# A change to a kernel

A Trainium2 kernel in Tile for eight cores. Each change is traced through the code before it is run; then its result is given, and at the end why.

## The inputs

From the reference program:

~~~python
D_MODEL = 1024
BATCH = 1
SEQ = 512
DEPTH = 1
N_META = 16
CHUNK = 64
N_PAD = CHUNK - N_META
GLA_HEADS = 4
GLA_DK = 128
GLA_DV = 256
GLA_KEY = GLA_HEADS * GLA_DK
GLA_VAL = GLA_HEADS * GLA_DV
GATE_RANK = 16
GATE_TAU = 16.0
SSM_WIDTH = D_MODEL
SSM_GROUP = 16
SSM_GROUPS = SSM_WIDTH // SSM_GROUP
SSM_STATE = 64
D_FF = 4 * D_MODEL
EPS = 1e-6
Q_END = GLA_KEY
K_END = Q_END + GLA_KEY
V_END = K_END + GLA_VAL
R_END = V_END + GLA_VAL
A_END = R_END + GATE_RANK
U_END = A_END + SSM_WIDTH
G1_END = U_END + D_MODEL
IN_WIDTH = G1_END + D_MODEL
kernel_name = "hybrid_gla_s5_gated_block"
~~~

The reference program's inputs, by name, type and shape, before any split over the cores:

~~~text
x: bfloat16 [1, 512, 1024]
meta_tokens: bfloat16 [16, 1024]
g_mix_pre: bfloat16 [1, 1024]
w_in: bfloat16 [1, 1024, 6160]
w_gate_up: bfloat16 [1, 16, 512]
b_gate: bfloat16 [1, 512]
gla_norm_g: bfloat16 [1, 4, 256]
w_o_gla: bfloat16 [1, 1024, 1024]
a_re: bfloat16 [1, 64, 64]
a_im: bfloat16 [1, 64, 64]
log_step: bfloat16 [1, 64]
b_re: bfloat16 [1, 64, 64, 16]
b_im: bfloat16 [1, 64, 64, 16]
c_re: bfloat16 [1, 64, 16, 64]
c_im: bfloat16 [1, 64, 16, 64]
d_skip: bfloat16 [1, 1024]
w_glu: bfloat16 [1, 1024, 2048]
b_glu: bfloat16 [1, 2048]
w_out: bfloat16 [1, 1024, 1024]
g_mix_post: bfloat16 [1, 1024]
g_ffn_pre: bfloat16 [1, 1024]
w_ff1: bfloat16 [1, 1024, 4096]
w_ff2: bfloat16 [1, 4096, 1024]
g_ffn_post: bfloat16 [1, 1024]
~~~

## The kernel

This version passes the check below. Parts that the changes do not touch are left out, as marked.

~~~python
import math
import concourse.bass as bass
from concourse import mybir
P = 128
GROUPS = [list(range(8))]
ALL = ("core_a", "core_b", "hbm")
PAIR = ("core_a", "core_b")
def input_shard_spec():
    return {
        "x": (None, ALL, None),
        "w_gate_up": (None, None, PAIR),
        "b_gate": (None, PAIR),
        "gla_norm_g": (None, PAIR, "hbm"),
        "a_re": (None, ALL, None),
        "a_im": (None, ALL, None),
        "log_step": (None, ALL),
        "b_re": (None, ALL, None, None),
        "b_im": (None, ALL, None, None),
        "c_re": (None, ALL, None, None),
        "c_im": (None, ALL, None, None),
        "d_skip": (None, ALL),
        "w_ff1": (None, None, ALL),
        "w_ff2": (None, ALL, None),
    }
def kernel(tc, ins, outs):
    nc = tc.nc
    bf = mybir.dt.bfloat16
    f32 = mybir.dt.float32
    u16 = mybir.dt.uint16
    A = mybir.AluOpType
    AF = mybir.ActivationFunctionType
    X = mybir.AxisListType.X
    out = outs[0]
    V, S, G, T, SP = nc.vector, nc.scalar, nc.gpsimd, nc.tensor, nc.sync
    EPS = 1e-6
    TWO_PI = 2.0 * math.pi * (1.0 - 2.0e-7)
    MAGIC = 12582912.0
    pid = SP.partition_id()
    head = pid // 2
    odd = pid % 2
    with tc.sbuf_pool(name="sb", bufs=1) as pool, tc.psum_pool(name="ps", bufs=8) as pp:
        cnt = [0]
        def sb(shape, dt, name, tag=None):
            return pool.tile(shape, dt, name=name, tag=tag or name)
        def ps(shape=(P, 512), dt=f32, name=None):
            cnt[0] += 1
            return pp.tile(list(shape), dt, name=name or f"ps{cnt[0]}", tag="bank")
        ms_ctx = tc.manual_schedule(engines={mybir.EngineType.Activation, mybir.EngineType.DVE, mybir.EngineType.PE, mybir.EngineType.Pool, mybir.EngineType.SP})
        ms_ctx.__enter__()
        S.preload_act_table_set("natural_log_exp_and_others")
        def after(inst, dep, why):
            tc.add_manual_dep(inst.ins, dep.ins.name,
                              mybir.DependencyInfo(mybir.DependencyClass.Sync, mybir.DependencyReason.DATA), reason=why)
        xo = sb([80, 1024], bf, "xo")
        SP.dma_start(out=xo[0:64], in_=ins["x"][0])
        SP.dma_start(out=xo[64:80], in_=ins["meta_tokens"][:, :])
        prm = sb([32, P], bf, "prm")
        prm2 = sb([20, P], bf, "prm2")
        S.dma_start(out=prm[24:32], in_=ins["g_mix_pre"][0].rearrange("(k p) -> k p", p=P))
        S.dma_start(out=prm[0:8].rearrange("g (f n) -> g f n", f=2), in_=ins["a_re"][0].unsqueeze(1).broadcast_to([8, 2, 64]))
        S.dma_start(out=prm[8:16].rearrange("g (f n) -> g f n", f=2), in_=ins["a_im"][0].unsqueeze(1).broadcast_to([8, 2, 64]))
# ... lines 62 to 64 left out
        ident = sb([P, P], bf, "ident")
        V.memset(ident[:], 0.0)
        G.affine_select(out=ident[:], in_=ident[:], pattern=[[-1, P]], compare_op=A.not_equal, fill=1.0, base=0, channel_multiplier=1)
        bb2 = sb([P, 2, 8, 16], bf, "bb2")
        bst, bsw = bb2[:, 0], bb2[:, 1]
        cld = sb([P, 2, 2, 64], bf, "cld")
        idx = sb([P, 84], f32, "idx")
        G.iota(idx[:, 0:9], pattern=[[1, 9]], base=0, channel_multiplier=0, allow_small_or_imprecise_dtypes=True)
        G.iota(idx[:, 9:17], pattern=[[-1, 8]], base=7, channel_multiplier=0, allow_small_or_imprecise_dtypes=True)
        G.iota(idx[:, 17:84], pattern=[[1, 67]], base=0, channel_multiplier=0, allow_small_or_imprecise_dtypes=True)
        G.dma_start(out=prm2[16:17], in_=ins["b_gate"][0:1, :])
        G.dma_start(out=prm2[17:18], in_=ins["gla_norm_g"][0])
        def wload(name, start, n):
            t = sb([P, 8, n], bf, name)
            return t, SP.dma_start(out=t[:], in_=ins["w_in"][0, :, bass.ds(start, n)].rearrange("(k p) n -> p k n", p=P))
        wa = sb([P, 8, 16], bf, "wa")
        SP.dma_start(out=wa[:], in_=ins["w_in"][0, :, 3072:3088].rearrange("(k p) n -> p k n", p=P))
        wgu = sb([16, 128], bf, "wgu")
        SP.dma_start(out=wgu[:], in_=ins["w_gate_up"][0])
        SP.dma_start(out=prm2[0:8], in_=ins["g_mix_post"][0].rearrange("(k p) -> k p", p=P))
        SP.dma_start(out=prm2[8:16], in_=ins["g_ffn_pre"][0].rearrange("(k p) -> k p", p=P))
        for i in range(2):
            SP.dma_start(out=prm2[18 + i:19 + i], in_=ins["b_glu"][0:1, bass.ds(pid * 128 + i * 1024, 128)])
        for hf, (n1, n2) in enumerate((("b_re", "b_im"), ("b_im", "b_re"))):
            r = slice(hf * 64, hf * 64 + 64)
            SP.dma_start(out=bb2[r, 0], in_=ins[n1][0].rearrange("g n h -> n g h"))
            SP.dma_start(out=bb2[r, 1], in_=ins[n2][0].rearrange("g n h -> n g h"))
        SP.dma_start(out=cld[:, 0, 0, :], in_=ins["c_re"][0].rearrange("g h n -> (g h) n"))
        SP.dma_start(out=cld[:, 0, 1, :], in_=ins["c_im"][0].rearrange("g h n -> (g h) n"))
        epst = sb([P, 1], f32, "epst")
        V.memset(epst[:], EPS)
        onesf = sb([P, 1], f32, "onesf")
        V.memset(onesf[:], 1.0)
# ... lines 98 to 100 left out
        V.memset(ones[:], 1.0)
        sg = sb([P, 1], f32, "sg")
        V.memset(sg[0:64], -1.0)
        V.memset(sg[64:128], 1.0)
        rst = sb([P, 528], bf, "rst")
        V.memset(rst[:], 1.0)
        V.memset(rst[:, 0:1], 0.0)
        V.memset(rst[:, 16:528].rearrange("p (c t) -> p c t", t=64)[:, :, 0:1], 0.0)
        maskf = sb([P, 64], f32, "maskf")
        V.memset(maskf[:], 1.0)
        ipad = sb([P, 8, 240], bf, "ipad")
        V.memset(ipad[:], 0.0)
        bbpad = sb([P, 8, 240], bf, "bbpad")
        V.memset(bbpad[:], 0.0)
        epad = sb([P, 8, 144], bf, "epad")
        sel = sb([P, 4, 2, P], bf, "sel")
        V.memset(sel[:], 0.0)
        sT = sb([P, 4, P], bf, "sT")
        V.memset(sT[:], 0.0)
        for hf in range(2):
            G.affine_select(out=maskf[hf * 64:hf * 64 + 64], in_=maskf[hf * 64:hf * 64 + 64], pattern=[[1, 64]],
                            compare_op=A.is_ge, fill=0.0, base=0, channel_multiplier=-1)
        mask = sb([P, 4, 64], u16, "mask")
        G.tensor_copy(mask[:], maskf[:].unsqueeze(1).broadcast_to([P, 4, 64]))
        sq = sb([80, 1024], bf, "sq")
        ssx = sb([80, 1], f32, "ssx")
        S.activation(sq[:], xo[:], AF.Square, accum_out=ssx[:])
        S.activation(ssx[:], ssx[:], AF.Ln, scale=1.0 / 1024, bias=epst[0:80])
        S.activation(ssx[:], ssx[:], AF.Exp, scale=-0.5)
        xn = sb([80, 1024], bf, "xn", "sq")
        V.tensor_scalar(xn[:], xo[:], ssx[:], None, op0=A.mult)
        ppm = ps((P, 32), bf)
        T.transpose(ppm[:], prm[:], ident[0:32, 0:32])
        prt = sb([P, 32], f32, "prt")
        V.tensor_copy(prt[:], ppm[:])
        ar, ai, dd, gpre = prt[:, 0:8], prt[:, 8:16], prt[:, 16:24], prt[:, 24:32]
        pt = ps((P, 8, 80), bf)
        for k in range(8):
            T.transpose(pt[:, k, :], xn[:, k * P:(k + 1) * P], ident[0:80, 0:80])
        xs_ = sb([P, 8, 64], bf, "xs_")
        xTm = sb([P, 8, 16], bf, "xTm")
        evx = V.tensor_tensor(out=xs_[:], in0=pt[:, :, 0:64], in1=gpre.unsqueeze(2).broadcast_to([P, 8, 64]), op=A.mult)
        V.tensor_tensor(out=xTm[:], in0=pt[:, :, 64:80], in1=gpre.unsqueeze(2).broadcast_to([P, 8, 16]), op=A.mult)
        xT = sb([P, 8, 8, 64], bf, "xT")
        def proj(w, n0=0, n=P):
            a_ = ps((n, 512))
            for k in range(8):
                T.matmul(a_[:], lhsT=w[:, k, n0:n0 + n], rhs=xT[:, :, k, :], start=(k == 0), stop=(k == 7))
            return a_
        def projm(w, n=P):
            a_ = ps((n, 16))
            for k in range(8):
                T.matmul(a_[:], lhsT=w[:, k, 0:n], rhs=xTm[:, k, :], start=(k == 0), stop=(k == 7))
            return a_
        xTf = xT[:].rearrange("p r k t -> p r (k t)")
        ga = sb([P, 8, 512], bf, "ga")
        orr = sb([P, 8, 2, 64], bf, "orr")
        orf = orr[:].rearrange("p r a t -> p r (a t)")
        zr_ = sb([P, 8, 64], bf, "zr_")
        yr = sb([P, 8, 64], bf, "yr")
        c_a = tc.collective(replica_groups=GROUPS, shared_outs=[xTf, ga[:], orf, zr_[:], yr[:]], sems=5)
        ca = c_a.__enter__()
        def gather(dst, src, i):
            ca.remote_dma_broadcast_einops(dst, src, remote_sem=ca.sems[i], repeat="R p f -> S p R f")
            ca.wait_inc(ca.sems[i], 16, acquire=[dst])
        def a2a(dst, src, i):
            ca.remote_dma_broadcast_einops(dst, src, remote_sem=ca.sems[i], rearrange="R p S f -> S p R f")
            ca.wait_inc(ca.sems[i], 16, acquire=[dst])
        gather(xTf, xs_[:].rearrange("p k t -> p (k t)"), 0)
        wu, ld = wload("wu", pid * 128 + 3088, 128)
        after(ld, evx, "send the rows first")
        wk, _ = wload("wk", head * 128 + 512, 128)
        wq, _ = wload("wq", head * 128, 128)
        wv, _ = wload("wv", pid * 128 + 1024, 128)
        wr, _ = wload("wr", pid * 128 + 2048, 128)
        wzs, _ = wload("wzs", pid * 128 + 5136, 128)
        wzg, _ = wload("wzg", pid * 128 + 4112, 128)
        wglu = []
        for i in (1, 0):
            t = sb([P, 8, 128], bf, f"wglu{i}")
            SP.dma_start(out=t[:], in_=ins["w_glu"][0, :, bass.ds(pid * 128 + i * 1024, 128)].rearrange("(k p) n -> p k n", p=P))
            wglu.append(t)
        gfpost = sb([P, 512], bf, "gfpost")
        for dh in range(2):
            SP.dma_start(out=gfpost[dh * 64:dh * 64 + 64], in_=ins["g_ffn_post"][0:1, dh * 512:(dh + 1) * 512].broadcast_to([64, 512]))
        wo = sb([P, 8, 1024], bf, "wo")
        wout = sb([P, 8, 1024], bf, "wout")
        wf1 = sb([P, 8, 512], bf, "wf1")
        wf2 = [sb([P, 2, 1024], bf, f"wf2{i}") for i in range(2)]
        big = []
        for k in range(0, 8, 2):
            big.append((wo[:, k:k + 2, :], ins["w_o_gla"][0, k * P:(k + 2) * P, :].rearrange("(k p) n -> p k n", p=P)))
        for k in range(0, 8, 2):
            big.append((wout[:, k:k + 2, :], ins["w_out"][0, k * P:(k + 2) * P, :].rearrange("(k p) n -> p k n", p=P)))
        for k in range(0, 8, 4):
            big.append((wf1[:, k:k + 4, :], ins["w_ff1"][0, k * P:(k + 4) * P, :].rearrange("(k p) n -> p k n", p=P)))
        for k in range(0, 4, 2):
            big.append((wf2[k // 2][:], ins["w_ff2"][0, k * P:(k + 2) * P, :].rearrange("(k p) n -> p k n", p=P)))
        prev = []
        def run_loads(n, dep=None):
            for i in range(n):
                o_, i_ = big.pop(0)
                d = SP.dma_start(out=o_, in_=i_)
                if i == 0 and dep is not None:
                    after(d, dep, "exchange first")
                prev.append(d)
                if len(prev) > 2:
                    after(d, prev[-3], "pace weight loads")
        run_loads(5)
        pwt = ps((16, 8, P), bf)
        for k in range(8):
            T.transpose(pwt[:, k, :], wa[:, k, :], ident[:])
        waT = sb([16, 8, P], bf, "waT")
        dt_ = sb([P, 8], f32, "dt_")
        S.activation(dt_[:], ls[:], AF.Exp)
        x1 = sb([P, 8], f32, "adt")
        V.tensor_tensor(out=x1[:], in0=ar, in1=dt_[:], op=A.mult)
        th = sb([P, 8], f32, "th")
        V.scalar_tensor_tensor(out=th[:], in0=ai, scalar=1.0 / (2 * math.pi), in1=dt_[:], op0=A.mult, op1=A.mult)
        magx = sb([P, 8, 17], f32, "magx")
        V.tensor_tensor(out=magx[:], in0=idx[:, 0:17].unsqueeze(1).broadcast_to([P, 8, 17]),
                        in1=x1[:].unsqueeze(2).broadcast_to([P, 8, 17]), op=A.mult)
        V.tensor_copy(waT[:, 0:4], pwt[:, 0:4])
        S.copy(waT[:, 4:8], pwt[:, 4:8])
        S.activation(magx[:], magx[:], AF.Exp)
        S.preload_act_table_set("silu_and_others")
        def frac(dst, src, tmp):
            V.tensor_scalar(tmp, src, MAGIC, -MAGIC, op0=A.add, op1=A.add)
            V.tensor_tensor(out=dst, in0=src, in1=tmp, op=A.subtract)
        t8a = sb([P, 8], f32, "t8a")
        frac(th[:], th[:], t8a[:])
        wg = sb([P, 8, P], bf, "wg")
        pwg = [ps((P, 4, P)) for hf in range(2)]
        for k in range(8):
            T.matmul(pwg[k // 4][:, k % 4, :], lhsT=waT[:, k, :], rhs=wgu[:], start=True, stop=True)
        ang = sb([P, 8, 17], f32, "ang")
        angt = sb([P, 8, 17], f32, "angt")
        th8 = sb([P, 8], f32, "th8")
        V.tensor_scalar(th8[:], th[:], 8.0, None, op0=A.mult)
        V.tensor_tensor(out=ang[:], in0=idx[:, 0:17].unsqueeze(1).broadcast_to([P, 8, 17]),
                        in1=th[:].unsqueeze(2).broadcast_to([P, 8, 17]), op=A.mult)
        V.tensor_scalar(t8a[:], th8[:], MAGIC, -MAGIC, op0=A.add, op1=A.add)
        V.tensor_scalar(angt[:], ang[:], MAGIC, -MAGIC, op0=A.add, op1=A.add)
        V.tensor_tensor(out=th8[:], in0=th8[:], in1=t8a[:], op=A.subtract)
        V.tensor_tensor(out=ang[:], in0=ang[:], in1=angt[:], op=A.subtract)
        V.tensor_copy(wg[:, 0:4, :], pwg[0][:])
        V.scalar_tensor_tensor(out=angt[:], in0=ang[:], scalar=-1.0, in1=ang[:], op0=A.mult, op1=A.max)
# ... lines 248 to 258 left out
        V.tensor_tensor(out=sq2[:], in0=ari, in1=ari, op=A.mult)
        den = sb([P, 8], f32, "den")
        V.tensor_tensor(out=den[:], in0=sq2[:, 0], in1=sq2[:, 1], op=A.add)
        V.reciprocal(den[:], den[:])
        V.tensor_scalar(ang2t[:], ang2[:], MAGIC, -MAGIC, op0=A.add, op1=A.add)
        V.tensor_tensor(out=ang2[:], in0=ang2[:], in1=ang2t[:], op=A.subtract)
        mq = sb([P, 2, 2, 8], f32, "mq")
        V.tensor_tensor(out=mq[:, 0], in0=ari, in1=den[:].unsqueeze(1).broadcast_to([P, 2, 8]), op=A.mult)
        V.tensor_scalar(mq[:, 1, 0], mq[:, 0, 1], sg[:], -1.0, op0=A.mult, op1=A.mult)
        V.tensor_scalar(mq[:, 1, 1], mq[:, 0, 0], sg[:], None, op0=A.mult)
        V.scalar_tensor_tensor(out=ang2t[:], in0=ang2[:], scalar=-1.0, in1=ang2[:], op0=A.mult, op1=A.max)
# ... lines 270 to 278 left out
        d0 = sb([P, 8, 66], f32, "d0")
# ... lines 280 to 296 left out
        V.tensor_tensor(out=pr[:], in0=magx[:], in1=cos1[:], op=A.mult)
        V.tensor_tensor(out=pi[:], in0=magx[:], in1=sin1[:], op=A.mult)
# ... lines 299 to 317 left out
        V.tensor_tensor(out=mq[:], in0=mq[:], in1=zz[:].unsqueeze(1).broadcast_to([P, 2, 2, 8]), op=A.mult)
        V.tensor_scalar(pis[:], pi[:], sg[:], None, op0=A.mult)
        fri = sb([P, 2, 8], f32, "fri")
        V.tensor_tensor(out=fri[:], in0=mq[:, :, 0], in1=mq[:, :, 1], op=A.add)
        def b4a(t, n):
            return t.unsqueeze(3).broadcast_to([P, 8, n, 16])
        def b4b(t, n):
            return t.unsqueeze(2).broadcast_to([P, 8, n, 16])
        V.tensor_copy(prb_[:], pr[:])
# ... lines 327 to 346 left out
        V.tensor_tensor(out=t16[:, 0], in0=bb2[:], in1=fri[:, 0].unsqueeze(1).unsqueeze(3).broadcast_to([P, 2, 8, 16]), op=A.mult)
        V.tensor_tensor(out=t16[:, 1], in0=bb2[:], in1=fri[:, 1].unsqueeze(1).unsqueeze(3).broadcast_to([P, 2, 8, 16]), op=A.mult)
        V.tensor_tensor(out=bbst[:], in0=t16[:, 0, 0], in1=t16[:, 1, 1], op=A.add)
        V.tensor_tensor(out=bbsw[:], in0=t16[:, 0, 1], in1=t16[:, 1, 0], op=A.subtract)
        bl = sb([P, 8, 8, 16], bf, "bl")
        w5 = sb([P, 8, 8, 16], bf, "w5")
        w6 = sb([P, 8, 8, 16], bf, "w6")
        V.tensor_tensor(out=w5[:], in0=b4a(prb_[:, :, 9:17], 8), in1=b4b(bbst[:], 8), op=A.mult)
        V.tensor_tensor(out=w6[:], in0=b4a(pis[:, :, 9:17], 8), in1=b4b(bbsw[:], 8), op=A.mult)
        V.tensor_tensor(out=bl[:], in0=w5[:], in1=w6[:], op=A.add)
# ... lines 357 to 359 left out
        u2 = sb([P, 8, 66], bf, "u2")
        def u2mat(gh):
            pu2 = ps((P, 4, 66))
            for g in range(4 * gh, 4 * gh + 4):
                for s_ in range(8):
                    o_ = 112 - 16 * s_
                    T.matmul(pu2[:, g % 4, :], lhsT=ipad[:, g, o_:o_ + P], rhs=uall[:, s_::8], start=(s_ == 0), stop=(s_ == 7))
            S.copy(u2[:, 4 * gh:4 * gh + 4, :], pu2[:])
# ... lines 368 to 375 left out
        V.tensor_tensor(out=mn[:], in0=mn[:], in1=lg[:], op=A.add)
        V.tensor_copy(bms[:, :, 0:64], pb[:, :, 64:128])
        V.tensor_scalar(bms[:, :, 64:128], pb[:, :, 0:64], -1.0, None, op0=A.mult)
        V.tensor_tensor(out=ew, in0=w1[:], in1=w2[:], op=A.subtract)
        bc = sb([P, 528], f32, "bc")
        V.tensor_tensor_scan(out=bc[:], data0=rst[:], data1=mn[:], initial=0.0, op0=A.mult, op1=A.add)
# ... lines 382 to 391 left out
        rot = sb([P, 8, 66], f32, "rot")
        rt = sb([P, 8, 66], f32, "rt")
        for gh in range(2):
            g4 = slice(4 * gh, 4 * gh + 4)
            V.tensor_tensor(out=rot[:, g4], in0=pvl[gh][0][:], in1=cost[:, g4, 0:66], op=A.mult)
            V.tensor_tensor(out=rt[:, g4], in0=pvl[gh][1][:], in1=sint[:, g4, 0:66], op=A.mult)
        df = sb([P, 528], f32, "df")
        V.tensor_tensor(out=df[:, 0:16], in0=bc[:, 0:16], in1=bc[:, 15:16].broadcast_to([P, 16]), op=A.subtract)
        V.tensor_tensor(out=df[:, 16:528].rearrange("p (c t) -> p c t", t=64), in0=bcm, in1=bcm[:, :, 32:33].broadcast_to([P, 8, 64]), op=A.subtract)
        ek = sb([P, 528], f32, "ek")
        eq = sb([P, 512], f32, "eq", "k0")
        cs = sb([P, 9], f32, "cs")
        cst_ = sb([P, 8], f32, "cst_")
        G.tensor_tensor(out=cst_[:], in0=bcm[:, :, 63], in1=bcm[:, :, 32], op=A.subtract)
        G.tensor_tensor(out=cs[:, 0:7], in0=cst_[:, 0:7], in1=bcm[:, 1:8, 32], op=A.add)
        G.tensor_copy(cs[:, 7:8], bcm[:, 0, 32:33])
        cosb = sb([P, 8, 64], bf, "cosb")
        sinb = sb([P, 8, 64], bf, "sinb")
        S.copy(cosb[:], cost[:, :, 1:65])
        S.copy(sinb[:], sint[:, :, 1:65])
        S.activation(ek[:], df[:], AF.Exp, scale=1.0 / 16)
        S.activation(eq[:], df[:, 16:528], AF.Exp, scale=-1.0 / 16)
        S.activation(cs[:, 0:8], cs[:, 0:8], AF.Exp, scale=-1.0 / 16)
        S.preload_act_table_set("gelu_apprx_tanh_and_others")
        tm = sb([P, 8, P], bf, "tm")
        def tmat(gh):
            ptt = ps((P, 4, P))
            for g in range(4 * gh, 4 * gh + 4):
                for s_ in range(8):
                    o_ = 112 - 16 * s_
                    T.matmul(ptt[:, g % 4, 16 * s_:], lhsT=bbpad[:, g, o_:o_ + P], rhs=epad[:, g, 0:P - 16 * s_], start=(s_ == 0), stop=False)
                T.matmul(ptt[:, g % 4, :], lhsT=ident[:], rhs=ddg[:, g, :], start=False, stop=True)
            S.copy(tm[:, 4 * gh:4 * gh + 4, :], ptt[:])
        tmat(0)
        tmat(1)
# ... lines 427 to 429 left out
        qT = sb([P, 512], bf, "qT")
        V.tensor_tensor(out=rot[:], in0=rot[:], in1=rt[:], op=A.add)
        ww = sb([P, 8, 66], bf, "ww")
        V.tensor_tensor_scan(out=ww[:].rearrange("p g c -> p (g c)"), data0=d0[:].rearrange("p g c -> p (g c)"),
                             data1=rot[:].rearrange("p g c -> p (g c)"), initial=0.0, op0=A.mult, op1=A.add)
        wc = sb([P, 8, 64], bf, "wc")
        wsn = sb([P, 8, 64], bf, "wsn")
        V.tensor_tensor(out=wc[:], in0=ww[:, :, 1:65], in1=cosb[:], op=A.mult)
        V.tensor_tensor(out=wsn[:], in0=ww[:, :, 1:65], in1=sinb[:], op=A.mult)
        V.tensor_tensor(out=kTm[:], in0=pkm[:], in1=ek[:, 0:16], op=A.mult)
        V.tensor_tensor(out=kT[:], in0=pk[:], in1=ek[:, 16:528], op=A.mult)
        V.scalar_tensor_tensor(out=qT[:], in0=pq[:], scalar=128.0 ** -0.5, in1=eq[:], op0=A.mult, op1=A.mult)
        identf = sb([P, P], f32, "identf")
        V.tensor_copy(identf[:], ident[:])
        j16 = sb([P, 16], f32, "j16")
        V.tensor_reduce(out=j16[:], in_=identf[:].rearrange("p (r j) -> p j r", j=16), axis=X, op=A.add)
        for m in range(4):
            for dh in range(2):
                V.tensor_copy(sel[:, m, dh, dh * 64 + m * 16:dh * 64 + (m + 1) * 16], j16[:])
        pairm = sb([P, 2, 64], f32, "pairm")
        V.tensor_tensor(out=pairm[:, 0, :], in0=identf[:, 0:64], in1=identf[:, 64:128], op=A.add)
        V.tensor_copy(pairm[:, 1, :], pairm[:, 0, :])
        gph = sb([P, 8, 64], f32, "gph", "ang2t")
        V.tensor_scalar(gph[:], gpost.unsqueeze(2).broadcast_to([P, 8, 64]), 0.5, None, op0=A.mult)
        c2 = sb([P, 8, 8, 16], bf, "c2")
        w3 = sb([P, 8, 8, 16], bf, "w3")
        w4 = sb([P, 8, 8, 16], bf, "w4")
        G.tensor_tensor(out=w3[:], in0=b4a(pis[:, :, 1:9], 8), in1=b4b(cst[:, 0], 8), op=A.mult)
        G.tensor_tensor(out=w4[:], in0=b4a(prb_[:, :, 1:9], 8), in1=b4b(cst[:, 1], 8), op=A.mult)
        G.tensor_tensor(out=c2[:], in0=w3[:], in1=w4[:], op=A.subtract)
        pvt = proj(wv)
        vT = sb([P, 512], bf, "vT", "sq")
        S.copy(vT[:], pvt[:])
        py = ps((P, 4, P))
        for g in range(8):
            o_ = py[(g // 4) * 64:(g // 4) * 64 + 64, g % 4, :]
            T.matmul(o_, lhsT=u2[:, g, 2:66], rhs=tm[:, g, :], start=True, stop=False)
            T.matmul(o_, lhsT=wc[:, g, :], rhs=epad[:, g, 16:144], start=False, stop=False)
            T.matmul(o_, lhsT=wsn[:, g, :], rhs=c2[:, g].rearrange("p t h -> p (t h)"), start=False, stop=True)
        yg = sb([P, 8, 4, 16], bf, "yg")
        S.activation(yg[:].rearrange("p t g h -> p g t h"), py[:].rearrange("p g (t h) -> p g t h", h=16), AF.Gelu_apprx_tanh)
        pkt = ps((P, 5, P), bf)
        for m in range(4):
            T.transpose(pkt[:, m, :], kT[:, m * P:(m + 1) * P], ident[:])
        T.transpose(pkt[0:16, 4, :], kTm[:], ident[:])
        kt = sb([P, 4, P], bf, "kt", "wk")
        ktm = sb([16, P], bf, "ktm")
# ... lines 477 to 479 left out
        for k in range(8):
            T.matmul(pvpm[:], lhsT=xTm[:, k, :], rhs=wv[:, k, :], start=(k == 0), stop=(k == 7))
        vvm = sb([16, P], bf, "vvm")
        S.copy(vvm[:], pvpm[:])
        psc = ps((P, 4, 64))
        for c in range(8):
            h_ = (c % 2) * 64
            T.matmul(psc[h_:h_ + 64, c // 2, :], lhsT=kT[:, c * 64:c * 64 + 64], rhs=qT[:, c * 64:c * 64 + 64], start=True, stop=True)
        pyt = ps((P, 8, 64))
        for t in range(8):
            for g2 in range(2):
                h_ = slice(g2 * 64, g2 * 64 + 64)
                T.matmul(pyt[h_, t, :], lhsT=yg[h_, t].rearrange("p g h -> p (g h)"), rhs=ident[h_, h_], start=True, stop=True)
        gs = sb([P, 512], bf, "gs")
        evg = V.tensor_copy(gs[:].rearrange("p (c t) -> p t c", t=8), pyt[:])
        for hf in range(2):
            h_ = slice(hf * 64, hf * 64 + 64)
            V.copy_predicated(out=sT[h_, :, hf * 64:hf * 64 + 64], mask=mask[h_], data=psc[h_])
        gather(ga[:], gs[:], 1)
        pvp = ps((P, 4, P), bf)
        for m in range(4):
# ... lines 501 to 528 left out
        for c in range(7):
            V.scalar_tensor_tensor(out=stb[:, c + 1, :], in0=stb[:, c, :], scalar=cs[:, c:c + 1], in1=stt[:, c, :], op0=A.mult, op1=A.add)
        tzg = sb([P, 512], f32, "tzg", "k2")
        V.scalar_tensor_tensor(out=sil[:], in0=sil[:], scalar=1.0, in1=prr[:], op0=A.add, op1=A.mult)
        zs_ = sb([P, 512], bf, "zs_")
        S.activation(tzg[:], pzg[:], AF.Tanh, scale=0.5)
        S.preload_act_table_set("natural_log_exp_and_others")
        V.tensor_scalar(zs_[:], tzg[:], 1.0, None, op0=A.add)
        a2a(zr_[:], zs_[:].rearrange("p (s t) -> p s t", t=64), 3)
        po = [ps((P, 4, 64)) for i in range(2)]
        for m in range(4):
            pom = po[m // 2][:].rearrange("p c t -> p (c t)")
            T.matmul(pom[:, (m % 2) * P:(m % 2 + 1) * P], lhsT=vv[:, m, :], rhs=sT[:, m, :], start=(m % 2 == 0), stop=False, skip_group_check=True)
            for c in (2 * m, 2 * m + 1):
                T.matmul(po[m // 2][:, c % 4, :], lhsT=stb[:, c, :], rhs=qT[:, c * 64:c * 64 + 64], start=False, stop=(c % 4 == 3), skip_group_check=True)
        pzs = ps()
        for k in range(4):
            T.matmul(pzs[:], lhsT=wzs[:, k, :], rhs=xT[:, :, k, :], start=(k == 0), stop=False)
        osq = sb([P, 512], bf, "osq")
        for hf in range(2):
            S.activation(osq[:, hf * 256:hf * 256 + 256], po[hf][:].rearrange("p c t -> p (c t)"), AF.Square)
        om = sb([P, 8, 2, 64], bf, "om", "rt")
        tb = sb([P, 512], f32, "tb", "k0")
        tzs = sb([P, 512], f32, "tzs", "mn")
        S.activation(tb[:], pB[:], AF.Exp, scale=-1.0, bias=nbg[:, 1:2])
        pss = ps()
        T.matmul(pss[:], lhsT=ones[:], rhs=osq[:], start=True, stop=True)
        for k in range(4, 8):
            T.matmul(pzs[:], lhsT=wzs[:, k, :], rhs=xT[:, :, k, :], start=False, stop=(k == 7))
        for hf in (1, 0):
            c4 = slice(4 * hf, 4 * hf + 4)
            V.scalar_tensor_tensor(out=om[:, c4, 0, :], in0=sil[:, hf * 256:hf * 256 + 256].rearrange("p (s t) -> p s t", t=64), scalar=gnh[:],
                                   in1=po[hf][:], op0=A.mult, op1=A.mult)
        evo = S.copy(om[:, :, 1, :], pss[:].rearrange("p (s t) -> p s t", t=64))
        a2a(orf, om[:].rearrange("p s a t -> p s (a t)"), 2)
        run_loads(2, evo)
        pA = ps()
        for k in range(8):
            T.matmul(pA[:], lhsT=wglu[1][:, k, :], rhs=ga[:, k, :], start=(k == 0), stop=(k == 7))
        S.activation(tzs[:], pzs[:], AF.Exp, scale=-1.0)
        V.tensor_scalar(tb[:], tb[:], 1.0, 0.5, op0=A.add, op1=A.mult)
        V.scalar_tensor_tensor(out=tb[:], in0=tzs[:], scalar=1.0, in1=tb[:], op0=A.add, op1=A.mult)
        S.activation(tb[:], tb[:], AF.Ln)
        S.activation(tb[:], tb[:], AF.Exp, scale=-1.0)
        so = sb([P, 4, 64], f32, "so")
        V.tensor_tensor(out=so[:], in0=orr[:, 0::2, 1, :], in1=orr[:, 1::2, 1, :], op=A.add)
        ys = sb([P, 512], bf, "ys")
        evy = V.scalar_tensor_tensor(out=ys[:], in0=pA[:], scalar=bga, in1=tb[:], op0=A.add, op1=A.mult)
        a2a(yr[:], ys[:].rearrange("p (s t) -> p s t", t=64), 4)
        c_a.__exit__(None, None, None)
        ha4 = sb([P, 4, 8, 2, 64], bf, "ha4", "xT")
        ha = [ha4[:, i] for i in range(4)]
        haf = [t.rearrange("p r j t -> p r (j t)") for t in ha]
        rp = [sb([P, 1024], bf, f"rp{m}", t) for m, t in enumerate(("wglu0", "wglu1", "wr", "wv"))]
        oa = sb([P, 8, 512], bf, "oa", "ga")
        c_b = tc.collective(replica_groups=GROUPS, shared_outs=haf + [r[:] for r in rp] + [oa[:]], sems=9)
        cb = c_b.__enter__()
        S.activation(so[:], so[:], AF.Ln, scale=1.0 / 256, bias=epst[:])
        ro = sb([P, 4, 64], bf, "ro")
        S.activation(ro[:], so[:], AF.Exp, scale=-0.5)
        on = sb([P, 4, 2, 64], bf, "on", "w4")
        V.tensor_tensor(out=on[:], in0=orr[:, :, 0, :].rearrange("p (h w) t -> p h w t", w=2),
                        in1=ro[:].unsqueeze(2).broadcast_to([P, 4, 2, 64]), op=A.mult)
        pxr = ps((P, 8, 64), bf)
        for k in range(8):
            T.transpose(pxr[:, k, :], xo[0:64, k * P:(k + 1) * P], ident[0:64, 0:64])
        pw1 = ps()
        for i in range(3):
            T.matmul(pw1[:], lhsT=ident[:], rhs=wo[:, 0, 0:512], start=True, stop=True)
        xrT = sb([P, 8, 64], bf, "xrT", "wu")
        V.tensor_copy(xrT[:], pxr[:])
        run_loads(2, evy)
        for k in range(8):
            S.activation(wf1[:, k, :], wf1[:, k, :], AF.Copy, scale=gfpre[:, k:k + 1])
        m1 = sb([P, 8, 64], f32, "m1", "lg")
        mx = sb([P, 8, 64], bf, "mx", "w3")
        for hf in range(2):
            pY = ps((P, 4, 64))
            j4 = slice(4 * hf, 4 * hf + 4)
            h2 = slice(2 * hf, 2 * hf + 2)
            for j in range(4 * hf, 4 * hf + 4):
                for k in range(8):
                    T.matmul(pY[:, j % 4, :], lhsT=wo[:, k, j * P:(j + 1) * P], rhs=on[:, k // 2, k % 2, :], start=(k == 0), stop=(k == 7))
            V.tensor_tensor(out=m1[:, j4], in0=zr_[:, j4], in1=pY[:], op=A.mult)
            V.tensor_tensor(out=mx[:, j4], in0=m1[:, j4], in1=yr[:, j4], op=A.add)
        pM = [ps((P, 4, 64)) for i in range(2)]
        for k4 in range(2):
            for j in range(8):
                for k in range(4 * k4, 4 * k4 + 4):
                    T.matmul(pM[j // 4][:, j % 4, :], lhsT=wout[:, k, j * P:(j + 1) * P], rhs=mx[:, k, :], start=(k == 0 and j % 4 == 0), stop=(k == 7), skip_group_check=True)
        sqt = sb([P, 8, 64], bf, "sqt", "w1")
        pMg = sb([P, 8, 64], f32, "pMg", "df")
        pS = ps((P, 64))
        for hf in range(2):
            j4 = slice(4 * hf, 4 * hf + 4)
            S.activation(sqt[:, j4], pM[hf][:], AF.Square)
            V.tensor_tensor(out=pMg[:, j4], in0=pM[hf][:], in1=gph[:, j4], op=A.mult)
            for j in range(4 * hf, 4 * hf + 4):
                T.matmul(pS[:], lhsT=ones[:], rhs=sqt[:, j, :], start=(j == 0), stop=(j == 7))
        rsm = sb([P, 64], f32, "rsm")
        S.activation(rsm[:], pS[:], AF.Ln, scale=0.25 / 1024, bias=epst[:])
        S.activation(rsm[:], rsm[:], AF.Exp, scale=-0.5)
        hT = sb([P, 8, 64], bf, "hT", "w2")
        for q in range(4):
            j2 = slice(2 * q, 2 * q + 2)
            V.tensor_tensor(out=pMg[:, j2], in0=pMg[:, j2], in1=rsm[:].unsqueeze(1).broadcast_to([P, 2, 64]), op=A.mult)
            V.tensor_tensor(out=hT[:, j2], in0=pMg[:, j2], in1=xrT[:, j2], op=A.add)
            cb.remote_dma_broadcast_einops(haf[q], hT[:, j2].rearrange("p j t -> p (j t)"), remote_sem=cb.sems[q], repeat="R p f -> S p R f")
        for q in range(4):
            cb.wait_inc(cb.sems[q], 16, acquire=[haf[q]])
        pw2 = ps()
        for i in range(4):
            T.matmul(pw2[:], lhsT=ident[:], rhs=wf2[0][:, 0, 0:512], start=True, stop=True)
        pH = ps((P, 4, P))
        for j in range(8):
            T.matmul(pH[(j // 4) * 64:(j // 4) * 64 + 64, j % 4, :], lhsT=hT[:, j, :], rhs=ident[:], start=True, stop=True)
        hrow = sb([P, 512], f32, "hrow", "ek")
        V.tensor_copy(hrow[:], pH[:].rearrange("p a b -> p (a b)"))
        sqf = sb([P, 512], bf, "sqf", "w5")
        ssf = sb([P, 2], f32, "ssf")
        S.activation(sqf[:], hrow[:], AF.Square, accum_out=ssf[:, 0:1])
        act = sb([P, 4, 4, 8, 16], bf, "act")
        rl = [sb([P, 512], bf, f"rl{i}", f"k{i + 1}") for i in range(2)]
        pfs = [ps() for f in range(4)]
        def ff1(f, q):
            for j in range(2):
                T.matmul(pfs[f][:], lhsT=wf1[:, 2 * q + j, f * P:(f + 1) * P], rhs=ha[q][:, :, j, :], start=(q == 0 and j == 0), stop=(q == 3 and j == 1))
        for q in range(2):
            for f in range(4):
                ff1(f, q)
        for f in range(4):
            ff1(f, 2)
            ff1(f, 3)
        for f in range(4):
            r_ = rl[f % 2]
            S.activation(r_[:], pfs[f][:], AF.Relu)
            rv = r_[:].rearrange("p (s m j) -> p m s j", m=4, j=16)
            V.tensor_tensor(out=act[:, f], in0=rv, in1=rv, op=A.mult)
        part = sb([P, 4, 1024], bf, "part", "wout")
        pF = ps()
        if True:
            for m in range(4):
                for dh in range(2):
                    pp2 = ps()
                    for f in range(4):
                        T.matmul(pp2[:], lhsT=act[:, f, m].rearrange("p s j -> p (s j)"), rhs=wf2[f // 2][:, f % 2, dh * 512:(dh + 1) * 512], start=(f == 0), stop=(f == 3))
                    (S.copy if dh else V.tensor_copy)(part[:, m, dh * 512:(dh + 1) * 512], pp2[:])
                if m == 0:
                    pHS = ps((P, 1))
                    T.matmul(pHS[:], lhsT=pairm[:].rearrange("p a b -> p (a b)"), rhs=ssf[:, 0:1], start=True, stop=True)
                    r2 = sb([P, 3], f32, "r2")
                    V.tensor_scalar(r2[:, 0:1], pHS[:], 1.0 / 1024, EPS, op0=A.mult, op1=A.add)
                    S.activation(r2[:, 2:3], r2[:, 0:1], AF.Ln)
                    V.tensor_scalar(r2[:, 2:3], r2[:, 2:3], -1.0, None, op0=A.mult)
                    V.reciprocal(r2[:, 0:1], r2[:, 0:1])
                    V.scalar_tensor_tensor(out=r2[:, 1:2], in0=r2[:, 0:1], scalar=1.0 / 1024, in1=r2[:, 0:1], op0=A.mult, op1=A.mult)
                cb.remote_dma_broadcast_einops(rp[m][:], part[:, m, :], remote_sem=cb.sems[4 + m], rearrange="R (S j) f -> S (R j) f", sizes={"j": 16})
            for m in range(4):
                cb.wait_inc(cb.sems[4 + m], 16, acquire=[rp[m][:]])
        for m in range(4):
            for dh in range(2):
                T.matmul(pF[:], lhsT=sel[:, m, dh, :], rhs=rp[m][:, dh * 512:(dh + 1) * 512], start=(m == 0 and dh == 0), stop=(m == 3 and dh == 1))
        S.activation(sqf[:], pF[:], AF.Square, accum_out=ssf[:, 1:2])
        pSS = ps((P, 1))
        T.matmul(pSS[:], lhsT=pairm[:].rearrange("p a b -> p (a b)"), rhs=ssf[:, 1:2], start=True, stop=True)
        rsf = sb([P, 1], f32, "rsf")
        S.activation(rsf[:], pSS[:], AF.Ln, scale=r2[:, 1:2], bias=epst[:])
        S.activation(rsf[:], rsf[:], AF.Exp, scale=-0.5, bias=r2[:, 2:3])
        of = sb([P, 512], f32, "of", "rot")
        V.scalar_tensor_tensor(out=of[:], in0=pF[:], scalar=rsf[:], in1=gfpost[:], op0=A.mult, op1=A.mult)
        ob = sb([P, 512], bf, "ob", "d0")
        V.tensor_tensor(out=ob[:], in0=of[:], in1=hrow[:], op=A.add)
        cb.remote_dma_broadcast_einops(oa[:], ob[:], remote_sem=cb.sems[8], repeat="R p f -> S p R f")
        cb.wait_inc(cb.sems[8], 16, acquire=[oa[:]])
        c_b.__exit__(None, None, None)
        ov = out[0].rearrange("(r t) d -> t r d", t=64)
        for dh in range(2):
            (SP if dh else S).dma_start(out=ov[:, :, dh * 512:(dh + 1) * 512], in_=oa[dh * 64:dh * 64 + 64])
        ms_ctx.__exit__(None, None, None)
~~~

## The check

Each version is built for the chip and then run in the instruction-level simulator with its race detector on. The run must end, and the outputs must be finite and agree with the reference within bounds. A version can fail by a data race, a semaphore race, a deadlock, NaN or inf, wrong values, a read of memory that it has not written, or a refusal by the build. The simulator fills memory that was never written with NaN and refuses most reads of bytes that still belong to an earlier tile. Tile gives a tile its slot at its first write; tiles of one tag take their slots in the order in which the code first writes them, while other ready work may be reordered; a deadlock over slots is found when the kernel is built.

## Change 1, to the kernel above

~~~diff
--- before.py
+++ after.py
@@ -1,6 +1,7 @@
 import math
 import concourse.bass as bass
 from concourse import mybir
+from concourse.libnrt import PhysicalAddress, get_dma_mask_from_physical, logical_to_physical_core_id
 P = 128
 GROUPS = [list(range(8))]
 ALL = ("core_a", "core_b", "hbm")
@@ -113,7 +114,7 @@
         bbpad = sb([P, 8, 240], bf, "bbpad")
         V.memset(bbpad[:], 0.0)
         epad = sb([P, 8, 144], bf, "epad")
-        sel = sb([P, 4, 2, P], bf, "sel")
+        sel = sb([P, 4, 64], bf, "sel")
         V.memset(sel[:], 0.0)
         sT = sb([P, 4, P], bf, "sT")
         V.memset(sT[:], 0.0)
@@ -180,9 +181,6 @@
             t = sb([P, 8, 128], bf, f"wglu{i}")
             SP.dma_start(out=t[:], in_=ins["w_glu"][0, :, bass.ds(pid * 128 + i * 1024, 128)].rearrange("(k p) n -> p k n", p=P))
             wglu.append(t)
-        gfpost = sb([P, 512], bf, "gfpost")
-        for dh in range(2):
-            SP.dma_start(out=gfpost[dh * 64:dh * 64 + 64], in_=ins["g_ffn_post"][0:1, dh * 512:(dh + 1) * 512].broadcast_to([64, 512]))
         wo = sb([P, 8, 1024], bf, "wo")
         wout = sb([P, 8, 1024], bf, "wout")
         wf1 = sb([P, 8, 512], bf, "wf1")
@@ -443,12 +441,12 @@
         V.tensor_copy(identf[:], ident[:])
         j16 = sb([P, 16], f32, "j16")
         V.tensor_reduce(out=j16[:], in_=identf[:].rearrange("p (r j) -> p j r", j=16), axis=X, op=A.add)
-        for m in range(4):
-            for dh in range(2):
-                V.tensor_copy(sel[:, m, dh, dh * 64 + m * 16:dh * 64 + (m + 1) * 16], j16[:])
-        pairm = sb([P, 2, 64], f32, "pairm")
-        V.tensor_tensor(out=pairm[:, 0, :], in0=identf[:, 0:64], in1=identf[:, 64:128], op=A.add)
-        V.tensor_copy(pairm[:, 1, :], pairm[:, 0, :])
+        for q in range(4):
+            V.tensor_copy(sel[:, q, q::4], j16[:])
+        t16r = sb([64, 16], f32, "t16r")
+        V.tensor_reduce(out=t16r[:], in_=identf[0:64, 0:64].rearrange("p (t q) -> p t q", q=4), axis=X, op=A.add)
+        pairm = sb([64, 16, 4], f32, "pairm")
+        V.tensor_copy(pairm[:], t16r[:].unsqueeze(2).broadcast_to([64, 16, 4]))
         gph = sb([P, 8, 64], f32, "gph", "ang2t")
         V.tensor_scalar(gph[:], gpost.unsqueeze(2).broadcast_to([P, 8, 64]), 0.5, None, op0=A.mult)
         c2 = sb([P, 8, 8, 16], bf, "c2")
@@ -575,14 +573,11 @@
         ys = sb([P, 512], bf, "ys")
         evy = V.scalar_tensor_tensor(out=ys[:], in0=pA[:], scalar=bga, in1=tb[:], op0=A.add, op1=A.mult)
         a2a(yr[:], ys[:].rearrange("p (s t) -> p s t", t=64), 4)
+        run_loads(2, evy)
+        gfpost = sb([64, 256], bf, "gfpost")
+        for q in range(4):
+            SP.dma_start(out=gfpost[q::4, :], in_=ins["g_ffn_post"][0:1, q * 256:(q + 1) * 256].broadcast_to([16, 256]))
         c_a.__exit__(None, None, None)
-        ha4 = sb([P, 4, 8, 2, 64], bf, "ha4", "xT")
-        ha = [ha4[:, i] for i in range(4)]
-        haf = [t.rearrange("p r j t -> p r (j t)") for t in ha]
-        rp = [sb([P, 1024], bf, f"rp{m}", t) for m, t in enumerate(("wglu0", "wglu1", "wr", "wv"))]
-        oa = sb([P, 8, 512], bf, "oa", "ga")
-        c_b = tc.collective(replica_groups=GROUPS, shared_outs=haf + [r[:] for r in rp] + [oa[:]], sems=9)
-        cb = c_b.__enter__()
         S.activation(so[:], so[:], AF.Ln, scale=1.0 / 256, bias=epst[:])
         ro = sb([P, 4, 64], bf, "ro")
         S.activation(ro[:], so[:], AF.Exp, scale=-0.5)
@@ -597,7 +592,6 @@
             T.matmul(pw1[:], lhsT=ident[:], rhs=wo[:, 0, 0:512], start=True, stop=True)
         xrT = sb([P, 8, 64], bf, "xrT", "wu")
         V.tensor_copy(xrT[:], pxr[:])
-        run_loads(2, evy)
         for k in range(8):
             S.activation(wf1[:, k, :], wf1[:, k, :], AF.Copy, scale=gfpre[:, k:k + 1])
         m1 = sb([P, 8, 64], f32, "m1", "lg")
@@ -611,6 +605,13 @@
                     T.matmul(pY[:, j % 4, :], lhsT=wo[:, k, j * P:(j + 1) * P], rhs=on[:, k // 2, k % 2, :], start=(k == 0), stop=(k == 7))
             V.tensor_tensor(out=m1[:, j4], in0=zr_[:, j4], in1=pY[:], op=A.mult)
             V.tensor_tensor(out=mx[:, j4], in0=m1[:, j4], in1=yr[:, j4], op=A.add)
+        ha4 = sb([P, 4, 8, 2, 64], bf, "ha4", "xT")
+        ha = [ha4[:, i] for i in range(4)]
+        haf = [t.rearrange("p r j t -> p r (j t)") for t in ha]
+        rp = [sb([P, 1024], bf, f"rp{m}", t) for m, t in enumerate(("wglu0", "wglu1", "wr", "wv"))]
+        oa = sb([64, 4, 8, 256], bf, "oa", "wo")
+        c_b = tc.collective(replica_groups=GROUPS, shared_outs=haf + [r[:] for r in rp] + [oa[:, m] for m in range(4)], sems=12)
+        cb = c_b.__enter__()
         pM = [ps((P, 4, 64)) for i in range(2)]
         for k4 in range(2):
             for j in range(8):
@@ -639,14 +640,18 @@
         pw2 = ps()
         for i in range(4):
             T.matmul(pw2[:], lhsT=ident[:], rhs=wf2[0][:, 0, 0:512], start=True, stop=True)
-        pH = ps((P, 4, P))
+        pH = [ps((64, 512)) for i in range(2)]
         for j in range(8):
-            T.matmul(pH[(j // 4) * 64:(j // 4) * 64 + 64, j % 4, :], lhsT=hT[:, j, :], rhs=ident[:], start=True, stop=True)
-        hrow = sb([P, 512], f32, "hrow", "ek")
-        V.tensor_copy(hrow[:], pH[:].rearrange("p a b -> p (a b)"))
-        sqf = sb([P, 512], bf, "sqf", "w5")
-        ssf = sb([P, 2], f32, "ssf")
-        S.activation(sqf[:], hrow[:], AF.Square, accum_out=ssf[:, 0:1])
+            T.matmul(pH[j // 4][:, (j % 4) * P:(j % 4 + 1) * P], lhsT=hT[:, j, :], rhs=ident[:], start=True, stop=True)
+        hnat = sb([64, 1024], bf, "hnat", "w6")
+        S.copy(hnat[:, 0:512], pH[0][:])
+        V.tensor_copy(hnat[:, 512:1024], pH[1][:])
+        hrow = sb([64, 4, 256], bf, "hrow", "ek")
+        hscr = nc.dram_tensor("hscr", [64, 1024], bf, kind="Internal")
+        SP.dma_start(out=hscr[:, :], in_=hnat[:])
+        SP.dma_start(out=hrow[:], in_=hscr[:, :].flatten().rearrange("(m p f) -> p m f", m=4, f=256))
+        sqf = sb([64, 256], bf, "sqf", "w5")
+        ssf = sb([64, 2, 4], f32, "ssf")
         act = sb([P, 4, 4, 8, 16], bf, "act")
         rl = [sb([P, 512], bf, f"rl{i}", f"k{i + 1}") for i in range(2)]
         pfs = [ps() for f in range(4)]
@@ -664,44 +669,70 @@
             S.activation(r_[:], pfs[f][:], AF.Relu)
             rv = r_[:].rearrange("p (s m j) -> p m s j", m=4, j=16)
             V.tensor_tensor(out=act[:, f], in0=rv, in1=rv, op=A.mult)
+        for m in range(4):
+            S.activation(sqf[:], hrow[:, m, :], AF.Square, accum_out=ssf[:, 0, m:m + 1])
+        pair = pairm[:].rearrange("p a b -> p (a b)")
         part = sb([P, 4, 1024], bf, "part", "wout")
-        pF = ps()
-        if True:
+        pFs = ps((64, 2, 256)), ps((64, 2, 256))
+        pF = [pFs[m // 2][:, m % 2, :] for m in range(4)]
+        of = sb([64, 4, 256], f32, "of", "rot")
+        ob = sb([64, 4, 256], bf, "ob", "d0")
+        rsf = sb([64, 4], f32, "rsf")
+        r2 = sb([64, 3, 4], f32, "r2")
+        def ff2(m):
+            for dh in range(2):
+                pp2 = ps()
+                for f in range(4):
+                    T.matmul(pp2[:], lhsT=act[:, f, m].rearrange("p s j -> p (s j)"), rhs=wf2[f // 2][:, f % 2, dh * 512:(dh + 1) * 512], start=(f == 0), stop=(f == 3))
+                (S.copy if dh else V.tensor_copy)(part[:, m, dh * 512:(dh + 1) * 512], pp2[:])
+            cb.remote_dma_broadcast_einops(rp[m][:], part[:, m, :], remote_sem=cb.sems[4 + m], rearrange="R (S j) f -> S (R j) f", sizes={"j": 16})
+            cb.wait_inc(cb.sems[4 + m], 16, acquire=[rp[m][:]])
+        def total(m):
+            for q in range(4):
+                T.matmul(pF[m], lhsT=sel[:, q, :], rhs=rp[m][:, q * 256:(q + 1) * 256], start=(q == 0), stop=(q == 3), skip_group_check=True)
+            S.activation(sqf[:], pF[m], AF.Square, accum_out=ssf[:, 1, m:m + 1])
+        def norm(m):
+            pSS = ps((64, 1))
+            T.matmul(pSS[:], lhsT=pair, rhs=ssf[:, 1, m:m + 1], start=True, stop=True)
+            S.activation(rsf[:, m:m + 1], pSS[:], AF.Ln, scale=r2[:, 1, m:m + 1], bias=epst[0:64])
+            S.activation(rsf[:, m:m + 1], rsf[:, m:m + 1], AF.Exp, scale=-0.5, bias=r2[:, 2, m:m + 1])
+            V.scalar_tensor_tensor(out=of[:, m], in0=pF[m], scalar=rsf[:, m:m + 1], in1=gfpost[:], op0=A.mult, op1=A.mult)
+            V.tensor_tensor(out=ob[:, m], in0=of[:, m], in1=hrow[:, m], op=A.add)
+        ff2(0)
+        pHS = ps((64, 4))
+        T.matmul(pHS[:], lhsT=pair, rhs=ssf[:, 0, :], start=True, stop=True)
+        V.tensor_scalar(r2[:, 0], pHS[:], 1.0 / 1024, EPS, op0=A.mult, op1=A.add)
+        S.activation(r2[:, 2], r2[:, 0], AF.Ln)
+        V.tensor_scalar(r2[:, 2], r2[:, 2], -1.0, None, op0=A.mult)
+        V.reciprocal(r2[:, 0], r2[:, 0])
+        V.scalar_tensor_tensor(out=r2[:, 1], in0=r2[:, 0], scalar=1.0 / 1024, in1=r2[:, 0], op0=A.mult, op1=A.mult)
+        ff2(1)
+        ff2(2)
+        total(0)
+        ff2(3)
+        norm(0)
+        total(1)
+        total(2)
+        norm(1)
+        norm(2)
+        total(3)
+        norm(3)
+        for arm in tc.SwitchCoreId([mybir.EngineType.Pool]):
+            rank = arm.logical % 8
+            dst = logical_to_physical_core_id(arm.logical - rank, arm.node_id_4)
+            to = PhysicalAddress.from_phys(dst, node_id=arm.node_id_4)
             for m in range(4):
-                for dh in range(2):
-                    pp2 = ps()
-                    for f in range(4):
-                        T.matmul(pp2[:], lhsT=act[:, f, m].rearrange("p s j -> p (s j)"), rhs=wf2[f // 2][:, f % 2, dh * 512:(dh + 1) * 512], start=(f == 0), stop=(f == 3))
-                    (S.copy if dh else V.tensor_copy)(part[:, m, dh * 512:(dh + 1) * 512], pp2[:])
-                if m == 0:
-                    pHS = ps((P, 1))
-                    T.matmul(pHS[:], lhsT=pairm[:].rearrange("p a b -> p (a b)"), rhs=ssf[:, 0:1], start=True, stop=True)
-                    r2 = sb([P, 3], f32, "r2")
-                    V.tensor_scalar(r2[:, 0:1], pHS[:], 1.0 / 1024, EPS, op0=A.mult, op1=A.add)
-                    S.activation(r2[:, 2:3], r2[:, 0:1], AF.Ln)
-                    V.tensor_scalar(r2[:, 2:3], r2[:, 2:3], -1.0, None, op0=A.mult)
-                    V.reciprocal(r2[:, 0:1], r2[:, 0:1])
-                    V.scalar_tensor_tensor(out=r2[:, 1:2], in0=r2[:, 0:1], scalar=1.0 / 1024, in1=r2[:, 0:1], op0=A.mult, op1=A.mult)
-                cb.remote_dma_broadcast_einops(rp[m][:], part[:, m, :], remote_sem=cb.sems[4 + m], rearrange="R (S j) f -> S (R j) f", sizes={"j": 16})
-            for m in range(4):
-                cb.wait_inc(cb.sems[4 + m], 16, acquire=[rp[m][:]])
+                cb.remote_dma(oa[:, m, rank, :], ob[:, m, :], remote_sem=cb.sems[8 + m], pid=to.pnc, routing_id=to.rid,
+                              dma_engine_mask=get_dma_mask_from_physical(arm.pa.phys, dst))
+            if rank == 0:
+                for m in range(4):
+                    n = 0
+                    for r in range(8):
+                        src = logical_to_physical_core_id(arm.logical + r, arm.node_id_4)
+                        n += bin(get_dma_mask_from_physical(src, dst)).count("1")
+                    cb.wait_inc(cb.sems[8 + m], n, acquire=[oa[:, m]])
+        c_b.__exit__(None, None, None)
+        ov = out[0].rearrange("t d -> (t d)").rearrange("(r m p f) -> m p r f", r=8, m=4, f=256)
         for m in range(4):
-            for dh in range(2):
-                T.matmul(pF[:], lhsT=sel[:, m, dh, :], rhs=rp[m][:, dh * 512:(dh + 1) * 512], start=(m == 0 and dh == 0), stop=(m == 3 and dh == 1))
-        S.activation(sqf[:], pF[:], AF.Square, accum_out=ssf[:, 1:2])
-        pSS = ps((P, 1))
-        T.matmul(pSS[:], lhsT=pairm[:].rearrange("p a b -> p (a b)"), rhs=ssf[:, 1:2], start=True, stop=True)
-        rsf = sb([P, 1], f32, "rsf")
-        S.activation(rsf[:], pSS[:], AF.Ln, scale=r2[:, 1:2], bias=epst[:])
-        S.activation(rsf[:], rsf[:], AF.Exp, scale=-0.5, bias=r2[:, 2:3])
-        of = sb([P, 512], f32, "of", "rot")
-        V.scalar_tensor_tensor(out=of[:], in0=pF[:], scalar=rsf[:], in1=gfpost[:], op0=A.mult, op1=A.mult)
-        ob = sb([P, 512], bf, "ob", "d0")
-        V.tensor_tensor(out=ob[:], in0=of[:], in1=hrow[:], op=A.add)
-        cb.remote_dma_broadcast_einops(oa[:], ob[:], remote_sem=cb.sems[8], repeat="R p f -> S p R f")
-        cb.wait_inc(cb.sems[8], 16, acquire=[oa[:]])
-        c_b.__exit__(None, None, None)
-        ov = out[0].rearrange("(r t) d -> t r d", t=64)
-        for dh in range(2):
-            (SP if dh else S).dma_start(out=ov[:, :, dh * 512:(dh + 1) * 512], in_=oa[dh * 64:dh * 64 + 64])
+            (S if m % 2 else SP).dma_start(out=ov[m], in_=oa[:, m])
         ms_ctx.__exit__(None, None, None)
~~~

### Trace

1. Hunks in order.
 - Import of `PhysicalAddress` and two core-id helpers.
 - `sel` becomes [P,4,64]. `gfpost` and its load leave the early part.
 - `sel` is filled by `sel[:, q, q::4]`; `t16r` [64,16] is new; `pairm` becomes [64,16,4].
 - `run_loads(2, evy)` moves up, and `gfpost` [64,256] loads after it.
 - `ha4`, `rp`, `oa` and the opening of `c_b` move below the `pY` loop; `oa` becomes [64,4,8,256] on tag "wo"; sems 9 to 12.
 - `pH` becomes two [64,512] banks; `hnat` (tag "w6"); DRAM `hscr`; `hrow` bf16 on "ek".
 - The tail becomes `ff2`, `total`, `norm` per m, with two `pFs` banks, a Pool-only `SwitchCoreId`, sends to rank 0, and four output DMAs.

2. Layout. `hscr` is flat 64×1024, read as `(m p f)` with f=256, p=64, m=4. One m is 16384 elements, or 16 tokens, and p = 4t+q. `gfpost[q::4]` takes columns q*256..q*256+255, which agrees. `j16[k,j]` is 1 where k%16 is j, so `sel[:, q, q::4]` sends row 16R+j to output partition 4j+q. For q=0 columns 0,4,..,60 are set, and for q=3 columns 3,7,..,63; all others stay at zero from `V.memset(sel[:], 0.0)`. The four matmuls of `total` add over q, and each partition gets only its own quarter. The map closes.

3. `pairm`. `t16r[k,t]` sums `identf[k, 4t+q]` over q, so it is 1 where k//4 is t. Broadcast over 4 columns, the 64×64 matrix adds the four quarters of one token. Operands are `pair` [64,64] and `ssf[:, 0, :]` [64,4], both fp32, with output [64,4]. `r2[:, i]` is [64,4] throughout, and its slices `r2[:, 1, m:m+1]` are [64,1] pointers. The formulas are those of the old m==0 block. Closed.

4. Output view. 8·4·64·256 = 524288 = 512·1024. `ov[m]` is [64,8,256], as is `oa[:, m]`. Element (r,m,p,f) is row 64r+16m+p//4, column (p%4)·256+f. The sender with rank r fills `oa[:, m, rank, :]`. Agreed.

5. PSUM groups. Do two groups in one bank spoil each other? `total(0)` opens bank pFs[0], columns 0–255, and ends at q=3. `total(1)` then clears the bank's bits. The Trainium skill's PSUM page says that `first_mm` clears bits and not data, and group 0 adds nothing more. Reads of `pF[0]` by ScalarE and VectorE in `total(0)` and `norm(0)` come before `total(1)` in the code; same-bank accesses of two engines within a tile are serialized. The same holds for `total(3)` after `norm(2)`. Closed.

6. PSUM slots. `pFs[0]` takes a slot at `total(0)`, not at its tile call. After it come pp2, pp2 (ff2(3)), pSS0, pFs[1], pSS1, pSS2, pSS3: eight tiles including pFs[0], with eight slots. Even in strict rotation none waits for pFs[0]. Earlier, `pH` uses two banks and `pfs` four; `pH` is drained by `S.copy` and `V.tensor_copy` before the loop over `f`. No cycle.

7. Pool order. Each `ff2(m)` sends m and then waits on sems[4+m] for 16. Send 0 depends on nothing remote in this phase. `total(0)` sits on PE between ff2(2) and ff2(3) and needs only wait 0, which needs every core's send 0. Wait 2 needs every send 2, ahead of which no `total` stands. Send 3 needs `total(0)` on PE, satisfied by then. No loop across cores.

8. Tags. `oa` is 4·8·256·2 = 16384 bytes; `wo` is 8·1024·2 = 16384. The last reads of `wo` are the `pY` matmuls, now before `c_b` opens. `hnat` 2048 against w6 2048; `hrow` 2048 against ek 2112; `ob` 2048 against d0 2112; `of` 4096 against rot 2112, a growth of 1984. `sel` gives back 1536, `gfpost` 512, `pairm` 256. The total does not grow materially. `ha` and `rp` keep their tags, and no use of `cb` precedes the new opening: the first is the `haf[q]` send.

9. Loads. `run_loads(2, evy)` only moves, so the pops from `big` keep their order, and the `wf1` scaling still follows. `evy` exists at the new place. `gfpost` is first read in `norm(0)`, far later. Its destination steps four partitions in dim 0, and the DMA page takes the partition from dim 0, so it is addressable. Nothing closes against it.

10. `hscr`. The write is `SP.dma_start(out=hscr[:, :], in_=hnat[:])`, followed by a read into `hrow` from the same queue. The Trainium skill's DMA page says that one queue does not order a read after a write; a wait on the completion is needed. No `after` is written here. Tile generates semaphores from recorded RAW accesses, and both DMAs name the same DRAM tensor. If raw DRAM tensors are recorded, the wait exists; if only pool tiles are, this is a race. The printed lines do not decide it. It remains a possible fault.

11. Engines. `S.activation(sqf[:], hrow[:, m, :], ..., accum_out=ssf[:, 0, m:m+1])` has [64,256] operands and a [64,1] accumulator. `scalar_tensor_tensor` in `norm` has one PSUM input. All operands start at partition 0. GpSimd touches no PSUM: the sends read `ob` in SBUF. Closed.

12. Final gather. Each core's Pool arm sends four [64,256] blocks to rank 0, sems[8+m]. The waiter's count `n` sums the bits of `get_dma_mask_from_physical(src, dst)` over r=0..7, the same function whose mask the sender passes with `arm.pa.phys, dst`. One increment per engine in the mask makes the counts equal, self-send included. In this collective each of these sems is raised only by the eight cores' sends of its own m, and `n` is the total of them, so no other send of it can fill it. All four `ob` pieces are written before the sends.

13. Other ranks. On ranks 1 to 7 no one sends into `oa`, and the wait is under `if rank == 0`. The output DMAs from `oa` still run there. Are those bytes unwritten? They held `wo`, so physically they are finite weights, but the new tile `oa` has no writer on those cores. If the outputs of those cores are compared, or such a read is refused there, the version fails. The delivery to rank 0 alone fits a result collected from the first core of the group. The printed lines leave this open.

14. Weighing. Layout, PSUM, slots, tags, Pool order and semaphore counts all close. Two doubts stay. The larger is the read of `oa` on ranks 1 to 7, which would be a read of another tile's data. The smaller is the order of the two `hscr` DMAs. Neither is certain from the code. The riskiest new access is the remote write into `oa` on rank 0, closed by `cb.wait_inc(cb.sems[8 + m], n, acquire=[oa[:, m]])`. A pass is the likelier forecast.

Verdict before the run: it passes the check (chance of passing: 60 in 100).

### Result

The version read memory that it had not written, or went out of bounds.

~~~text
concourse.bass_interp.WorkerFailure: Worker process crashed during simulation: 2 (exit code 1), 3 (exit code 1), 4 (exit code 1), 5 (exit code 1), 6 (exit code 1), 7 (exit code 1), 8 (exit code 1)
Worker 2 raised RuntimeError: Attempt to read data for sbuf tensor oa_1020 (id: 155) accessed memory that's potentially conflicting with
- wo_225 (line 45, id: 49)
(The other workers' errors are in this exception's `raised`, and on stderr.)
~~~

## Trying a fix

Step 13 found this fault: workers 2 to 8 are ranks 1 to 7, and their output DMAs read `oa_1020` over bytes still owned by `wo_225`. A repair must give `oa` a local writer on every core; a memset before `c_b` opens keeps the delivery to rank 0.

~~~diff
--- before.py
+++ after.py
@@ -611,4 +611,5 @@
         rp = [sb([P, 1024], bf, f"rp{m}", t) for m, t in enumerate(("wglu0", "wglu1", "wr", "wv"))]
         oa = sb([64, 4, 8, 256], bf, "oa", "wo")
+        V.memset(oa[:], 0.0)
         c_b = tc.collective(replica_groups=GROUPS, shared_outs=haf + [r[:] for r in rp] + [oa[:, m] for m in range(4)], sems=12)
         cb = c_b.__enter__()
~~~

The memset takes the slot after the last `pY` read of `wo`, so every output read meets bytes of `oa`. On rank 0 the peers' blocks replace the zeros, provided the opening of `c_b` orders them after the memset. Ranks 1 to 7 then store zeros, which fails if their outputs are compared. The order of the two `hscr` DMAs could still show as a race. No space is added, so a pass is somewhat likelier. Chance of passing: 66 in 100.

The patched version passed the check.

The run confirms that the memset ends the refusal and that the outputs meet the check; the patched version was not run on a chip. The patch ends the refused read but keeps four stores of zeros on each of seven ranks, which serve no one if only rank 0's result counts. The message prints the refusal for worker 2 alone; that the other six met the same one is inferred from their running the same code. "A repair must give `oa` a local writer on every core" is too strong: keeping the output DMAs from running on ranks 1 to 7 would also remove the read.

## Why change 1 failed

The deciding rule is the stated check: the simulator refuses most reads of bytes that still belong to an earlier tile, and the output DMA's read of `oa` is such a read. A tile's bytes are its own only once they are written through it, and a declared count writes none of them: `wait_inc`, as used here, executes nothing and fills nothing. Before the change the broadcast into `oa[:]` wrote the tile on all eight cores, so each output read had a writer.

By the code, a chip running the failing version would store old `wo` bytes on ranks 1 to 7, and the patched version stores zeros there. Rank 0's result is the same in both, so the memset only quiets the check: it changes nothing in the result that rank 0 delivers.

The trace in hindsight. Step 13 found the place and then left it: "The printed lines leave this open." It had already written that the bytes "held `wo`" and that `oa` "has no writer on those cores". The output loop lies outside `if rank == 0`, and the check states the refusal as a rule, so for `oa` nothing was open. Step 14 then said "Neither is certain from the code", which is wrong of `oa`. It also ranked a pass above the fault.

Step 7 is also wrong in saying that Pool "waits on sems[4+m] for 16": the declaration itself holds no engine, and the later uses of `rp[m]` wait. Its finding of no cycle survives. The two `hscr` DMAs of step 10 stand unchanged in the patched version, and the race detector accepted them there.

To carry over. When a broadcast is replaced by sends to one core, check on every other core who writes the destination tile before each read outside the rank's branch. If the tile reuses another tile's tag and has no writer there, the simulator refuses most such reads, a DMA's source read included, even when the value is unused.
